# A change to a kernel

A Trainium2 kernel in Tile for eight cores. Each change is traced through the code before it is run; then its result is given, and at the end why.

## The inputs

From the reference program:

~~~python
D_MODEL = 1024
BATCH = 1
SEQ = 512
DEPTH = 2
N_META = 16
MLA_HEADS = 8
MLA_Q_RANK = 256
MLA_KV_RANK = 128
MLA_NOPE = 64
MLA_ROPE = 32
MLA_V = 64
ROPE_THETA = 10000.0
ATT_BLOCK = 128
DN_HEADS = 4
DN_DK = 128
DN_DV = 128
DN_CONV = 4
DN_CHUNK = 64
CV_CH = 512
CV_WIDTH = 31
D_FF = 2816
N_EXPERTS = 8
TOP_K = 2
D_FF_EXPERT = 1408
ALPHA = (2 * DEPTH) ** 0.25
BETA = (8 * DEPTH) ** -0.25
EPS = 1e-6
NEG_INF = -1e30
MLA_QK = MLA_NOPE + MLA_ROPE
DN_QKV = 2 * DN_HEADS * DN_DK + DN_HEADS * DN_DV
IN_SIZES = (MLA_Q_RANK, MLA_KV_RANK, MLA_ROPE, DN_QKV, DN_HEADS * DN_DV, DN_HEADS, DN_HEADS, CV_CH, CV_CH, D_MODEL, D_MODEL, D_MODEL)
IN_COLS = sum(IN_SIZES)
kernel_name = 'hybrid_gated_mla_deltanet_conformer_moe'
~~~

The reference program's inputs, by name, type and shape, before any split over the cores:

~~~text
x: bfloat16 [1, 512, 1024]
meta_tokens: bfloat16 [16, 1024]
w_in: bfloat16 [2, 1024, 6568]
mla_q_norm: bfloat16 [2, 256]
mla_w_uq: bfloat16 [2, 256, 768]
mla_kv_norm: bfloat16 [2, 128]
mla_w_ukv: bfloat16 [2, 128, 1024]
dn_conv_w: bfloat16 [2, 4, 1536]
dn_a_log: bfloat16 [2, 4]
dn_dt_bias: bfloat16 [2, 4]
dn_o_norm: bfloat16 [2, 128]
cv_dw_w: bfloat16 [2, 31, 512]
cv_dw_b: bfloat16 [2, 512]
cv_ln_g: bfloat16 [2, 512]
cv_ln_b: bfloat16 [2, 512]
w_br_mla: bfloat16 [2, 512, 1024]
w_br_dn: bfloat16 [2, 512, 1024]
w_br_cv: bfloat16 [2, 512, 1024]
w_mix_out: bfloat16 [2, 1024, 1024]
ln1_g: bfloat16 [2, 1024]
ln1_b: bfloat16 [2, 1024]
ln2_g: bfloat16 [2, 1024]
ln2_b: bfloat16 [2, 1024]
ffn_w_gate: bfloat16 [1, 1024, 2816]
ffn_w_up: bfloat16 [1, 1024, 2816]
ffn_w_down: bfloat16 [1, 2816, 1024]
moe_w_router: bfloat16 [1, 1024, 8]
moe_w_gate: bfloat16 [1, 8, 1024, 1408]
moe_w_up: bfloat16 [1, 8, 1024, 1408]
moe_w_down: bfloat16 [1, 8, 1408, 1024]
~~~

## The kernel

This version passes the check below. Parts that the changes do not touch are left out, as marked.

~~~python
import numpy as np
import ml_dtypes
import concourse.bass as bass
from concourse import mybir
BF = mybir.dt.bfloat16
HF = mybir.dt.float16
F32 = mybir.dt.float32
I32 = mybir.dt.int32
AF = mybir.ActivationFunctionType
OP = mybir.AluOpType
AX = mybir.AxisListType
G8 = [list(range(8))]
ALPHA = 4.0 ** 0.25
EPS = 1e-6
CORES = ("core_a", "core_b", "hbm")
O_Z, O_B, O_A, O_CA, O_CB, O_G = 1952, 2464, 2468, 2472, 2984, 3496
DBG = None
def input_shard_spec():
    return {
        "x": (None, CORES, None),
        "mla_w_uq": (None, None, CORES),
        "mla_w_ukv": (None, None, CORES),
        "ffn_w_gate": (None, None, CORES),
        "ffn_w_up": (None, None, CORES),
        "moe_w_gate": (None, CORES, None, None),
        "moe_w_up": (None, CORES, None, None),
        "moe_w_down": (None, CORES, None, None),
    }
def _consts():
    i = np.arange(128)
    ident = np.eye(128)
# ... lines 32 to 38 left out
    id2 = np.concatenate([np.tile(np.eye(64), (2, 1)), np.zeros((128, 64))], 1)
# ... lines 40 to 49 left out
    cs = np.zeros((8, 80, 32))
# ... lines 51 to 64 left out
        cs=cs.reshape(8 * 80, 32).astype(np.float32), eye=eye.astype(np.float32),
        io=np.broadcast_to(np.arange(1, 529), (128, 528)).astype(np.float16),
        valid=valid.reshape(256, 5).astype(np.float32),
    )
def kernel(tc, ins, outs):
    nc = tc.nc
    out = outs[0]
    V, S, P, T, Y = nc.vector, nc.scalar, nc.gpsimd, nc.tensor, nc.sync
    C = {k: nc.inline_tensor(v, name="c_" + k) for k, v in _consts().items()}
# ... lines 74 to 79 left out
    def drain(g):
        for _ in g:
            pass
    def zip_(*gs):
        gs = list(gs)
        while gs:
            for g in list(gs):
                try:
                    next(g)
                except StopIteration:
                    gs.remove(g)
            yield
    def merge(main, fill):
        for _ in main:
            next(fill, None)
            yield
    def delay(g, n):
        for _ in range(n):
            yield
        yield from g
    es = contextlib.ExitStack()
    with es:
        es.enter_context(tc.manual_schedule())
        cp = es.enter_context(tc.sbuf_pool(name="const", bufs=1))
        wp = es.enter_context(tc.sbuf_pool(name="wts", bufs=1))
        ap = es.enter_context(tc.sbuf_pool(name="act", bufs=1))
        pb = es.enter_context(tc.psum_pool(name="pb", bufs=2))
        ps = es.enter_context(tc.psum_pool(name="ps", bufs=1))
        pd = es.enter_context(tc.psum_pool(name="pd", bufs=3))
        def dn(dt=F32):
            return pd.tile([128, 512 if dt == F32 else 1024], dt, name="dn", tag="dn")
        def big():
            return pb.tile([128, 1024], F32, name="big", tag="big")
        def sm(dt=F32):
            return ps.tile([128, 512 if dt == F32 else 1024], dt, name="sm", tag="sm")
        def mm(o, l, r, st=True, sp=True):
            T.matmul(o, lhsT=l, rhs=r, start=st, stop=sp)
        def tap(name, a):
            if DBG == name:
                p, f = a.shape[0], a.free_size()
                P.dma_start(out=out[0, 0:p, 0:f], in_=a)
        x0 = ap.tile([80, 1024], BF, name="x0", tag="gR")
        Y.dma_start(out=x0[16:80, :], in_=ins["x"][0])
        Y.dma_start(out=x0[0:16, :], in_=ins["meta_tokens"][:, :])
        cm_ = cp.tile([128, 3, 128], BF, name="cm")
        S.dma_start(out=cm_[:], in_=C["cm"][:, :].rearrange("p (a b) -> p a b", a=3))
        identb, mneg, onesb = [cm_[:, i] for i in range(3)]
        cb = cp.tile([128, 8, 128], HF, name="cb")
        ident, ones, id2, sl, upi, b8, b32, b128 = [cb[:, i] for i in range(8)]
        cf = cp.tile([128, 4, 128], F32, name="cf")
        ut, msgn, onesf, idf = [cf[:, i] for i in range(4)]
        mt = cp.tile([128, 528], F32, name="mt")
        cst = cp.tile([80, 32], F32, name="cst")
        hot = cp.tile([128, 8], F32, name="hot")
        valid = cp.tile([128, 5], F32, name="valid")
        def load_consts():
            Y.dma_start(out=cb[:], in_=C["cb"][:, :].rearrange("p (a b) -> p a b", a=8))
            Y.dma_start(out=cst[:], in_=C["cs"][bass.ds(pid * 80, 80), :])
        def load_consts2():
            Y.dma_start(out=valid[:], in_=C["valid"][bass.ds(pid % 2 * 128, 128), :])
            Y.dma_start(out=cf[:], in_=C["cf"][:, :].rearrange("p (a b) -> p a b", a=4))
        def load_consts3():
            Y.dma_start(out=mt[:], in_=C["mt"][:, :])
            Y.dma_start(out=hot[:], in_=C["eye"][bass.ds(pid, 1), :].rearrange("o (p f) -> (o p) f", f=8))
        flight = []
        def wload(o, i):
            d = Y.dma_start(out=o, in_=i)
            if len(flight) >= 3:
                tc.add_manual_dep(d.ins, flight[-3].ins.name, mybir.DependencyInfo(mybir.DependencyClass.Sync, mybir.DependencyReason.DATA), reason="bounded prefetch")
            flight.append(d)
        def bc(a, n, ax):
            a = a.unsqueeze(ax)
            sh = list(a.shape)
            sh[ax] = n
            return a.to_broadcast(sh)
        def load_params():
            pr = ap.tile([128, 2, 128], BF, name="pr", tag="d_zg")
            prc = ap.tile([4, 2, 3, 128], BF, name="prc", tag="tb")
# ... lines 158 to 170 left out
            alog = cp.tile([128, 4], BF, name="alog")
# ... lines 172 to 174 left out
        ci = {nm: ap.tile([128, 292], HF, name="ci" + nm) for nm in "kqv"}
        hc = ap.tile([128, 560], HF, name="hc")
        hx = ap.tile([128, 8, 544], HF, name="hx")
        cgx = ap.tile([128, 4, 528], HF, name="cgx")
        cn = ap.tile([80, 512], HF, name="cn")
# ... lines 180 to 185 left out
        hres = ap.tile([128, 8, 80], F32, name="hres", tag="hres")
        hown = ap.tile([128, 8, 80], HF, name="hown", tag="hown")
# ... lines 188 to 194 left out
        def res0():
            for h in range(2):
                V.tensor_copy(hres[:, 4 * h:4 * h + 4, :], x0v[h])
        def gather(o, i):
            with tc.collective(replica_groups=G8, shared_outs=[o], sems=1) as cc:
                (r,) = cc.sems
                n = cc.remote_dma_broadcast_einops(o, i, remote_sem=r, repeat="R p f -> S p R f")
                cc.wait_inc(r, n, acquire=[o])
        def gather_tok(own, gx, pad=0):
            n0 = own.shape[2] - 64
            xv = gx[:, :, pad + 16:pad + 528].rearrange("p k (r x) -> p k r x", r=8)
            with tc.collective(replica_groups=G8, shared_outs=[xv], sems=1) as cc:
                n = cc.remote_dma_broadcast_einops(xv, own[:, :, n0:n0 + 64], remote_sem=cc.sems[0], repeat="R p k x -> S p k R x")
                cc.wait_inc(cc.sems[0], n, acquire=[xv])
            if n0:
                V.tensor_copy(gx[:, :, pad:pad + 16], own[:, :, 0:16])
            return gx
        def load_params2():
            pr = cp.tile([128, 2, 128], BF, name="pr2")
            P.memset(pr[:], 0.0)
            for i, n in enumerate(["cv_ln_g", "cv_ln_b"]):
                for l in range(2):
                    Y.dma_start(out=pr[4 * i:4 * i + 4, l, :].rearrange("q (r p) -> q r p", r=8),
                                in_=ins[n][l].rearrange("(r q p) -> q r p", r=8, q=4))
            for i, n in enumerate(["ln1_g", "ln1_b", "ln2_g", "ln2_b"]):
                Y.dma_start(out=pr[8 + 8 * i:16 + 8 * i, :, :], in_=ins[n][:, :].rearrange("l (a b) -> a l b", a=8))
            return pr
        def prep_params(l, pr, prc, alog):
# ... lines 223 to 226 left out
            prt = cp.tile([128, 34], F32, name=f"prt{l}")
            V.tensor_copy(prt[:, 0:12], pt[:, 128:140])
            V.tensor_copy(prt[:, 12:34], pt[:, 12:34])
            negA = cp.tile([128, 2], F32, name=f"negA{l}")
# ... lines 231 to 234 left out
        def prep_taps(prt, negA):
            dg = {}
            wst = cp.tile([128, 16, 64], HF, name="wst")
            for nm, pc in (("k", 4), ("q", 0), ("v", 8)):
                dg[nm] = cp.tile([128, 4, 128], HF, name="dg" + nm)
            def fill():
                for eng, nm, pc in ((V, "k", 4), (P, "q", 0), (P, "v", 8)):
                    for j in range(4):
                        eng.tensor_scalar(dg[nm][:, j, :], ident, prt[:, pc + j:pc + j + 1], None, op0=OP.mult)
                    if nm != "q":
                        yield
                for m in range(16):
                    P.tensor_scalar(wst[:, m, :], id2[:, 0:64], prt[:, 12 + m:13 + m], 0.5, op0=OP.mult, op1=OP.mult)
            return prt, negA, dg, wst, fill()
        def load_mixer_weights(l):
            w = ins["w_in"][l]
            W = {}
            kp = "(k p) n -> p k n"
            W["a"] = wp.tile([128, 8, 416], BF, name="wa")
            W["ba"] = wp.tile([128, 8, 2], BF, name="wba")
            def la():
                if l == 0:
                    Y.dma_start(out=W["a"][:], in_=w[:, 0:416].rearrange(kp, p=128))
                    return
                for k in range(0, 8, 2):
                    wload(W["a"][:, k:k + 2], w[k * 128:(k + 2) * 128, 0:416].rearrange(kp, p=128))
            def lc(nm, off):
                W[nm] = wp.tile([128, 8, 128], BF, name="w" + nm)
                wload(W[nm][:], w[:, bass.ds(pid // 2 * 128 + off, 128)].rearrange(kp, p=128))
# ... lines 264 to 272 left out
            W["uq"] = wp.tile([128, 2, 128], BF, name="wuq")
# ... lines 274 to 277 left out
            W["ukv"] = wp.tile([128, 128], BF, name="wukv")
# ... lines 279 to 281 left out
            W["cv"] = wp.tile([128, 8, 128], BF, name="wcv")
            wload(W["cv"][:, :, 0:64], w[:, bass.ds(pid * 64 + O_CA, 64)].rearrange(kp, p=128))
            wload(W["cv"][:, :, 64:128], w[:, bass.ds(pid * 64 + O_CB, 64)].rearrange(kp, p=128))
            W["g"] = wp.tile([128, 8, 3, 128], BF, name="wg")
# ... lines 286 to 289 left out
        def load_tail_weights(l):
            W = {}
            for n in ["cv", "mla", "dn"]:
                W[n] = wp.tile([128, 4, 1024], BF, name="wbr_" + n, tag="wbr_" + n)
                src = ins["w_br_" + n][l].rearrange("(q p) n -> q p n" if n == "dn" else "(r q p) n -> q r p n", q=4, **({} if n == "dn" else {"r": 8}))
                for q in range(4):
                    wload(W[n][:, q, :], src[q])
            W["mix"] = wp.tile([128, 8, 1024], BF, name="wmix", tag="wmix")
            src = ins["w_mix_out"][l].rearrange("(k p) n -> p k n", p=128)
            for k in range(8):
                wload(W["mix"][:, k, :], src[:, k, :])
            return W
        def rsq(src, n, nm, scale, eps=EPS):
            p = src.shape[0]
            x, y, w, r = [ap.tile([p, n], F32, name=t + nm) for t in ("rx", "ry", "rw", "rr")]
            x, y, w, r = x[:], y[:], w[:], r[:]
            V.tensor_scalar(x, src, 256.0 * scale, 256.0 * eps, op0=OP.mult, op1=OP.add)
            V.tensor_scalar(y.bitcast(I32), x.bitcast(I32), -0.5, float(0x5F3759DF), op0=OP.mult, op1=OP.add)
            V.tensor_tensor(w, x, y, op=OP.mult)
            V.tensor_tensor(r, w, y, op=OP.mult)
            V.scalar_tensor_tensor(y, r, -3.0, y, op0=OP.add, op1=OP.mult)
            V.scalar_tensor_tensor(w, r, -3.0, w, op0=OP.add, op1=OP.mult)
            V.tensor_tensor(r, w, y, op=OP.mult)
            V.scalar_tensor_tensor(y, r, -12.0, y, op0=OP.add, op1=OP.mult)
            return y
        def send(rx, src, pat, **kw):
            with tc.collective(replica_groups=G8, shared_outs=[rx[:]], sems=1) as cc:
                i_ = cc.remote_dma_broadcast_einops(rx[:], src, remote_sem=cc.sems[0], rearrange=pat, **kw)
                cc.wait_inc(cc.sems[0], i_, acquire=[rx[:]])
        TOK = "R (q p) S x -> S (R p) q x"
        def c_path(hown, W, PR):
# ... lines 321 to 323 left out
            ca = ap.tile([80, 416], F32, name="ca", tag="tg", bufs=2)
            V.tensor_copy(ca[:], c[0:80, 0:416])
            ss = ap.tile([80, 2], F32, name="ss")
            jk = ap.tile([80, 256], F32, name="jk", tag="tg", bufs=2)
            V.scalar_tensor_tensor(jk[:], ca[:, 0:256], 1.0 / 256, ca[:, 0:256], op0=OP.mult, op1=OP.mult, accum_out=ss[:, 0:1])
            V.scalar_tensor_tensor(jk[:, 0:128], ca[:, 256:384], 1.0 / 128, ca[:, 256:384], op0=OP.mult, op1=OP.mult, accum_out=ss[:, 1:2])
            t1 = ap.tile([80, 4, 16], F32, name="ropet")
# ... lines 331 to 346 left out
            cgo = ap.tile([128, 4, 80], HF, name="cgo")
# ... lines 348 to 352 left out
        def mixer(l, cpath, hx, W, WT, PR):
# ... lines 354 to 356 left out
            for n in ("mla", "cv"):
                rx[n] = ap.tile([128, 4, nt], HF, name="rx_" + n)
            rx["dn"] = ap.tile([128, 8, nt], HF, name="rx_dn")
            rx["g"] = ap.tile([128, 8, 3, nt], HF, name="rx_g")
            st = {"l": l}
            n3 = 288
            def to_rm(fn, t, src):
                fn(t[:, :, x0_:x0_ + 64], src[:, 0:512].rearrange("p (r x) -> p r x", r=8))
                if l == 0:
                    fn(t[:, :, 0:16], bc(src[:, 512:528], 8, 1))
            def proj(p, w, meta=True):
                for k in range(8):
                    mm(p[:, 0:512], w(k), hx[:, k, 32:544], k == 0, k == 7)
                    if k in (2, 5):
                        yield
                if meta:
                    for k in range(8):
                        mm(p[:, 512:528], w(k), hx[:, k, 16:32], k == 0, k == 7)
                yield
            def conformer():
                p = big()
                yield from proj(p, lambda k: W["cv"][:, k, :])
                tb = ap.tile([64, 528], F32, name="tb", tag="tb")
# ... lines 380 to 394 left out
                cR = ap.tile([64, 8, nt], HF, name="cR", tag="cR")
# ... lines 396 to 399 left out
            def gates():
                gR = ap.tile([128, 3, 8, nt], HF, name="gR", tag="gR")
                pend = None
                def fin(b, p):
                    tg = ap.tile([128, 528], F32, name="tg", tag="tg", bufs=2)
                    m_ = 528 if l == 0 else 512
                    S.activation(tg[:, 0:m_], p[:, 0:m_], AF.Tanh, scale=0.5)
                    yield
                    to_rm(lambda o, i: V.tensor_scalar(o, i, 0.5, 0.5, op0=OP.mult, op1=OP.add), gR[:, b], tg)
# ... lines 409 to 413 left out
            def mla():
# ... lines 415 to 421 left out
                qT = ap.tile([128, 528], HF, name="qT", tag="qT")
                V.tensor_tensor(qT[:], p[:, 0:528], mt[:], op=OP.mult)
                kT = ap.tile([128, 528], HF, name="kT", tag="kT")
# ... lines 425 to 436 left out
                vt = ap.tile([128, 5, 64], HF, name="vt")
                S.copy(vt[:, 0:4], p[:, 0:256].rearrange("p (c x) -> p c x", c=4))
                S.copy(vt[0:16, 4], p[0:16, 256:320])
                mR = ap.tile([64, 8, nt], HF, name="mR", tag="mR")
                def chunk(i):
# ... lines 442 to 452 left out
                    st_ = ap.tile([128, 3], F32, name="st", bufs=2)
                    V.reduce_max(st_[0:nq, 0:1], p[0:nq, 496:512 + n], axis=AX.X, negate=True)
                    yield
                    pr = ap.tile([128, 528], HF, name="pr_", tag="pr_", bufs=2)
# ... lines 457 to 467 left out
                    pts = ap.tile([128, 640], HF, name="pts", tag="pts", bufs=2)
# ... lines 469 to 488 left out
            def c3(t, n=96):
                return t[:, 0:3 * n].rearrange("p (c x) -> p c x", c=3)
            def dt(nm, n=96, p=96):
                return ap.tile([p, 3, n], HF, name="d_" + nm, tag="d_" + {"UT": "P2", "TT": "P2T", "G": "sv", "QT": "P4T", "N32": "sv", "MT": "kbe", "w": "vb", "N96": "sq"}.get(nm, nm))
            def dproj(w):
                p = dn()
                for k in range(8):
                    mm(p[:, 0:n3], w[:, k, :], hx[:, k, bass.ds(hoff, n3)], k == 0, k == 7)
                return p
            def silu(p, nm):
                t = ap.tile([128, n3], F32, name="d_th", tag="d_th", bufs=2)
                S.activation(t[:], p[:, 0:n3], AF.Tanh, scale=0.5)
                s = ap.tile([128, n3], HF, name="d_s" + nm, tag="d_s" + nm)
                V.scalar_tensor_tensor(s[:], t[:], 1.0, p[:, 0:n3], op0=OP.add, op1=OP.mult)
                return s
            def split(r, n):
                h_, l_ = ap.tile([96, n], HF, name=f"d_rh{n}"), ap.tile([96, n], HF, name=f"d_rl{n}")
                V.tensor_copy(h_[:], r)
                V.tensor_tensor(l_[:], r, h_[:], op=OP.subtract)
                return h_, l_
            def spread(p, h_, l_, o):
                for cc in range(3):
                    for t, s_ in ((h_, True), (l_, False)):
                        mm(p[:, cc * 96:(cc + 1) * 96], t[:, o + cc:o + cc + 1].to_broadcast([96, 128]), ident[0:96, 0:96], s_, not s_)
            m0, m1 = valid[:, 3:4], valid[:, 4:5]
            def zgate():
                p = dproj(W["z"])
                yield
                sz = silu(p, "z")
                zg = ap.tile([128, 3, n3], HF, name="d_zg", tag="d_zg")
                for i, m_ in ((0, m0), (1, m1)):
                    V.tensor_scalar(zg[:, i, :], sz[:], prt[:, 32:33], m_, op0=OP.mult, op1=OP.mult)
                st["zg"] = zg
                yield
            def dn_front():
# ... lines 524 to 527 left out
                bas = ap.tile([96, 3, 2], F32, name="d_bas")
# ... lines 529 to 531 left out
                d1 = ap.tile([96, 8, 3], F32, name="d_1")
# ... lines 533 to 547 left out
                def conv(nm):
                    p = dn()
                    for j in range(4):
                        mm(p[:, 0:n3], dgs[nm][:, j, :], ci[nm][:, 1 + j:1 + j + n3], j == 0, j == 3)
                    return p
                sk = silu(conv("k"), "k")
                sqk = ap.tile([128, n3], BF, name="d_qk", tag="d_N")
# ... lines 555 to 559 left out
                sqq = ap.tile([128, n3], BF, name="d_qq", tag="d_qq")
# ... lines 561 to 568 left out
                R = dn()
# ... lines 570 to 572 left out
                ssn = ap.tile([96, 6], F32, name="d_ssn")
# ... lines 574 to 579 left out
                cd = ap.tile([128, 3], F32, name="d_cd")
                V.tensor_tensor(kds, pg[0:96, 8:11], gc, op=OP.subtract)
                S.activation(cd[:], pg[:, 8:11], AF.Exp)
                EG = ap.tile([128, n3], HF, name="d_EG")
# ... lines 584 to 586 left out
                D = ap.tile([96, 3, 96], F32, name="d_D", tag="d_D")
# ... lines 588 to 594 left out
            def dn_core():
# ... lines 596 to 599 left out
                kn = ap.tile([128, n3], HF, name="d_kn")
                qn = ap.tile([128, n3], HF, name="d_qn")
# ... lines 602 to 608 left out
                def prod(pairs, m=96, n=96):
                    p = dn()
                    for cc in range(3):
                        for i, (a, b) in enumerate(pairs):
                            mm(p[0:m, cc * n:(cc + 1) * n], a if a is ident96 else a[:, cc, :], b[:, cc, :], i == 0, i == len(pairs) - 1)
                    return c3(p[0:m, :], n)
                def ev(p, nm, eng, n=96, m=96):
                    t = dt(nm, n, m)
                    S.copy(t[:], p) if eng is S else V.tensor_copy(t[:], p)
                    return t
                def msk(a, m, nm):
                    t = dt(nm)
                    V.tensor_tensor(t[:], a, bc(m[0:96, 0:96], 3, 1), op=OP.mult)
                    return t
                gml = ap.tile([96, 3, 96], F32, name="d_gml", tag="d_gml")
                for cc in range(3):
                    V.scalar_tensor_tensor(gml[:, cc, :], gm[:, cc, :], nb_[:, cc:cc + 1], sl[0:96, 0:96], op0=OP.mult, op1=OP.mult)
                N = dt("N")
# ... lines 627 to 631 left out
                E = msk(N[:], b8, "E")
                ET = msk(c3(pt[0:96, :]), b8, "ET")
                X, XT = dt("X"), dt("XT")
# ... lines 635 to 640 left out
                gmu = ap.tile([96, 3, 96], HF, name="d_gmu")
# ... lines 642 to 644 left out
                Z = ev(prod([(ident96, X), (P2T, X)]), "Z", S)
                ZT = ev(prod([(ident96, XT), (P2, XT)]), "ZT", V)
# ... lines 647 to 655 left out
                X = ev(prod([(ident96, Z), (P4T, Z)]), "X", S)
                XT = ev(prod([(ident96, ZT), (Z, P4T)]), "XT", V)
                yield
                E, ET = ev(prod([(XT, N32)]), "E", S), ev(prod([(N32, XT)]), "ET", V)
# ... lines 660 to 666 left out
                Z = ev(prod([(ident96, X), (ET, X)]), "Z", S)
                ZT = ev(prod([(ident96, XT), (X, ET)]), "ZT", V)
# ... lines 669 to 671 left out
                X = ev(prod([(ident96, Z), (E2T, Z)]), "X", S)
                XT = ev(prod([(ident96, ZT), (Z, E2T)]), "XT", V)
                yield
                E, ET = ev(prod([(XT, N96)]), "E", S), ev(prod([(N96, XT)]), "ET", V)
                yield
                qd = ap.tile([128, n3], HF, name="d_qd")
                V.tensor_tensor(qd[:], qn[:], EG[:], op=OP.mult)
                UT = ev(prod([(ident96, ET), (E, ET)]), "UT", V)
                yield
                XT = ev(prod([(ident96, XT), (X, UT)]), "TT", V)
# ... lines 682 to 688 left out
                MT = dt("MT", 128, 128)
                p = prod([(w, kd)], 128, 128)
                Sb = ap.tile([128, 128], HF, name="d_Sb", bufs=2)
# ... lines 692 to 694 left out
                QT = dt("QT", 96, 128)
# ... lines 696 to 699 left out
                for cc in (1, 2):
# ... lines 701 to 705 left out
                    Sb = ap.tile([128, 128], HF, name="d_Sb", bufs=2)
                    S.copy(Sb[:], sp_[:, 0:128])
                    yield
                Sg = ap.tile([128, 8, 128], HF, name="d_Sg", tag="tg", bufs=2)
                with tc.collective(replica_groups=G8, shared_outs=[Sg[:]], sems=1) as cc_:
                    i_ = cc_.remote_dma_broadcast_einops(Sg[:], Sb[:], remote_sem=cc_.sems[0], repeat="R p f -> S p R f")
                    cc_.wait_inc(cc_.sems[0], i_, acquire=[Sg[:]])
                pt = dn(HF)
                T.transpose(pt[:, 0:128], MT[:, 0, :], ident)
                T.transpose(pt[:, 128:256], MT[:, 1, :], ident)
                M01 = ap.tile([128, 2, 128], HF, name="d_M01")
# ... lines 717 to 722 left out
                G2 = ap.tile([128, 96], HF, name="d_G2")
# ... lines 724 to 732 left out
            def dn_out():
# ... lines 734 to 736 left out
                osq = ap.tile([128, n3], BF, name="d_osq", tag="d_qq")
                S.activation(osq[:], po[:, 0:n3], AF.Square)
                of = ap.tile([128, 2, n3], F32, name="d_of", tag="tb")
# ... lines 740 to 747 left out
                dR = ap.tile([128, 8, nt], HF, name="dR", tag="d_gml")
# ... lines 749 to 762 left out
        def ln_fm(xr, nt, gcol, bcol, prt, own_only=False):
            p = sm()
            for k in range(8):
                mm(p[:, 0:nt], onesf, xr[:, k, :], k == 0, k == 7)
            mu = ap.tile([128, 80], F32, name="lnmu")
            V.tensor_scalar(mu[:, 0:nt], p[:, 0:nt], 1.0 / 1024, None, op0=OP.mult)
            xc = ap.tile([128, 8, nt], F32, name="lnxc", tag="tb")
            V.tensor_tensor(xc[:], xr, bc(mu[:, 0:nt], 8, 1), op=OP.subtract)
            sq = ap.tile([128, 8, nt], BF, name="lnsq", tag="pts", bufs=2)
            S.activation(sq[:], xc[:], AF.Square)
            p = sm()
            for k in range(8):
                mm(p[:, 0:nt], onesb, sq[:, k, :], k == 0, k == 7)
            rs = rsq(p[:, 0:nt], nt, "ln", 1.0 / 1024)
            V.tensor_tensor(xc[:], xc[:], bc(rs, 8, 1), op=OP.mult)
            V.tensor_tensor(xc[:], xc[:], bc(prt[:, gcol:gcol + 8], nt, 2), op=OP.mult)
            ho = ap.tile([128, 8, nt], HF, name="hown", tag="hown")
            V.tensor_tensor(ho[:], xc[:], bc(prt[:, bcol:bcol + 8], nt, 2), op=OP.add)
            if own_only:
                return ho, None
            def residual():
                hr = ap.tile([128, 8, nt], F32, name="hres", tag="hres")
                V.tensor_tensor(hr[:], xc[:], bc(prt[:, bcol:bcol + 8], nt, 2), op=OP.add)
                return hr
            return ho, residual
        def m8(p, nt):
            return p[:].rearrange("p (m x) -> p m x", m=8)[:, :, 0:nt]
        def branch(rx, nt, W, b, n, src, big_):
            for m in range(8):
                for q in range(4):
                    mm(big_[:, m * 128:m * 128 + nt], W[n][:, q, m * 128:(m + 1) * 128], src[:, q, :], q == 0, q == 3)
                if m % 3 == 2:
                    yield
            yield
        def gated(rx, nt, b, p):
            t = ap.tile([128, 8, nt], F32, name=f"mg{b}", tag="tb" if b == 2 else "tg", bufs=1 if b == 2 else 2)
            V.tensor_tensor(t[:], m8(p, nt), rx["g"][:, :, b, :], op=OP.mult)
            return t
        def tail_pre(rx, nt, W, prt_, st):
# ... lines 802 to 811 left out
            mu = ap.tile([128, 80], F32, name="lnmu")
            S.mul(mu[:, 0:nt], p[:, 0:nt], 1.0 / 512)
            xc = ap.tile([128, 4, nt], F32, name="cvxc", tag="pr_", bufs=2)
            yield
            V.tensor_tensor(xc[:], cvt[:], bc(mu[:, 0:nt], 4, 1), op=OP.subtract)
            sq = ap.tile([128, 4, nt], BF, name="cvsq", tag="pts", bufs=2)
# ... lines 818 to 826 left out
            th = ap.tile([128, 4, nt], F32, name="cvth", tag="pr_", bufs=2)
            S.activation(th[:], xc[:], AF.Tanh, scale=0.5)
            V.tensor_scalar(th[:], th[:], 0.5, 0.5, op0=OP.mult, op1=OP.add)
            cvy = ap.tile([128, 4, nt], HF, name="cvy")
# ... lines 831 to 840 left out
        def tail_post(rx, nt, hres, W, st):
            dy = ap.tile([128, 4, nt], HF, name="dy")
# ... lines 843 to 847 left out
            mb = ap.tile([128, 8, nt], HF, name="mb", tag="pts", bufs=2)
# ... lines 849 to 853 left out
            xr = ap.tile([128, 8, nt], F32, name="xr", tag="gR")
# ... lines 855 to 857 left out
        W = next(g)
        load_consts()
        LP = load_params()
# ... lines 861 to 865 left out
        PRA = [prep_params(l, *LP) for l in range(2)]
# ... lines 867 to 870 left out
        WT = load_tail_weights(0)
        wgu = wp.tile([128, 2, 8, 352], BF, name="wgu", tag="wgu")
        for i, n in enumerate(["ffn_w_gate", "ffn_w_up"]):
            wload(wgu[:, i], ins[n][0].rearrange("(k p) n -> p k n", p=128))
        wdn = wp.tile([128, 22, 1024], BF, name="wdn", tag="wdn")
# ... lines 876 to 878 left out
        PRL = cp.tile([128, 2, 40], F32, name="prl")
# ... lines 880 to 882 left out
        hres = res()
        tap("h1", hres[:].rearrange("p k x -> p (k x)"))
        rh = ap.tile([128, 22, 80], HF, name="rh", tag="gR")
        for t in range(3):
# ... lines 887 to 889 left out
            for i in range(2):
                for k in range(8):
                    mm(p[0:f, i * 512:(i + 1) * 512], wgu[:, i, k, t * 128:t * 128 + f], hx[:, k, 32:544], k == 0, k == 7)
                for k in range(8):
                    mm(pm[0:f, i * 16:i * 16 + 16], wgu[:, i, k, t * 128:t * 128 + f], hx[:, k, 16:32], k == 0, k == 7)
            sg = ap.tile([128, 528], HF, name="sg", tag="cR")
            S.activation(sg[0:f, 0:512], p[0:f, 0:512], AF.Silu)
            S.activation(sg[0:f, 512:528], pm[0:f, 0:16], AF.Silu)
            hd = ap.tile([128, 8, 80], HF, name=f"hid{t}", tag=("qT", "kT", "mR")[t])
            V.tensor_tensor(hd[0:f, :, 16:80], sg[0:f, 0:512].rearrange("p (r x) -> p r x", r=8), p[0:f, 512:1024].rearrange("p (r x) -> p r x", r=8), op=OP.mult)
            V.tensor_tensor(hd[0:f, :, 0:16], bc(sg[0:f, 512:528], 8, 1), bc(pm[0:f, 16:32], 8, 1), op=OP.mult)
            d = rh[:, 8 * t:8 * t + nq, :]
            with tc.collective(replica_groups=G8, shared_outs=[d], sems=1) as cc:
                i_ = cc.remote_dma_broadcast_einops(d, hd[0:f], remote_sem=cc.sems[0], rearrange=TOK, sizes={"p": 16})
                cc.wait_inc(cc.sems[0], i_, acquire=[d])
        PR1 = prep_taps(*PRA[1])
        drain(PR1[4])
        p = big()
        for q in range(22):
            for m in range(8):
                mm(p[:, m * 128:m * 128 + 80], wdn[:, q, m * 128:(m + 1) * 128], rh[:, q, :], q == 0 and m % 4 == 0, q == 21 and m % 4 == 3)
        xr = ap.tile([128, 8, 80], F32, name="xr", tag="gR")
        V.scalar_tensor_tensor(xr[:], hres[:], ALPHA, m8(p, 80), op0=OP.mult, op1=OP.add)
        hown, res = ln_fm(xr[:], 80, 24, 32, PRL[:, 0])
        gather_tok(hown, hx, 16)
        hres = res()
        tap("h2", hres[:].rearrange("p k x -> p (k x)"))
        W = list(load_mixer_weights(1))[-1]
        WT = load_tail_weights(1)
        wr = wp.tile([128, 8, 8], BF, name="wr")
        wload(wr[:], ins["moe_w_router"][0].rearrange("(k p) e -> p k e", p=128))
        wmg = wp.tile([128, 2, 8, 1408], BF, name="wmg", tag="wdn")
        for i, n in enumerate(["moe_w_gate", "moe_w_up"]):
            src = ins[n][0, 0].rearrange("(k p) n -> p k n", p=128)
            for k in range(8):
                wload(wmg[:, i, k], src[:, k])
        rx, nt, st = mixer(1, c_path(hown, W, PR1), hx, W, WT, PR1)
        hown, res = tail_post(rx, nt, hres[:, :, 16:80], WT, st)
        pl = dn()
        for k in range(8):
            mm(pl[0:64, 0:8], hown[:, k, :], wr[:, k, :], k == 0, k == 7)
        pt = dn(HF)
        for k in range(8):
            T.transpose(pt[0:64, k * 128:(k + 1) * 128], hown[:, k, :], ident)
        r1 = ap.tile([64, 4], F32, name="rt")
        lg, l2, e1 = [ap.tile([64, 8], F32, name="lg" + n) for n in "abc"]
        gd = ap.tile([64, 8], HF, name="gd")
        V.tensor_copy(lg[:], pl[0:64, 0:8])
        xg = ap.tile([64, 1024], HF, name="xg", tag="tg", bufs=2)
        S.copy(xg[:, 0:512], pt[0:64, 0:512])
        V.tensor_copy(xg[:, 512:1024], pt[0:64, 512:1024])
        V.reduce_max(r1[:, 0:1], lg[:], axis=AX.X, negate=True)
        V.tensor_scalar(l2[:], lg[:], r1[:, 0:1], None, op0=OP.add)
        S.activation(e1[:], l2[:], AF.Exp)
# ... lines 944 to 950 left out
        V.scalar_tensor_tensor(gd[:], e1[:], r1[:, 3:4], l2[:], op0=OP.mult, op1=OP.mult)
        hxf = hx[:].rearrange("p k x -> p (k x)")
        xt = hxf[:, 0:4096].rearrange("p (q f) -> p q f", q=4)
        gx = ap.tile([128, 4, 8], HF, name="gx")
        with tc.collective(replica_groups=G8, shared_outs=[xt, gx[:]], sems=2) as cc:
            i1 = cc.remote_dma_broadcast_einops(xt, xg[:], remote_sem=cc.sems[0], repeat="R (q p) f -> S (R p) q f", sizes={"p": 16})
            i2 = cc.remote_dma_broadcast_einops(gx[:], gd[:], remote_sem=cc.sems[1], repeat="R (q p) f -> S (R p) q f", sizes={"p": 16})
            cc.wait_inc(cc.sems[0], i1, acquire=[xt])
            cc.wait_inc(cc.sems[1], i2, acquire=[gx[:]])
        hres = res()
        io = ap.tile([128, 528], HF, name="io", tag="qT")
        Y.dma_start(out=io[:], in_=C["io"][:, :])
        wmd = []
        src = ins["moe_w_down"][0, 0].rearrange("(k p) n -> p k n", p=128)
        for k, n in ((0, "mla"), (4, "dn"), (8, "cv")):
            t = wp.tile([128, 4, 1024], BF, name=f"wmd{k}", tag="wbr_" + n)
            for k2 in range(k, min(k + 4, 11)):
                wload(t[:, k2 - k], src[:, k2])
                wmd.append(t[:, k2 - k])
        gs = ap.tile([128, 4, 8], F32, name="gs")
        ge, se, cn_, ps_ = [ap.tile([128, 4], F32, name="g" + n) for n in "escp"]
        sh = ap.tile([128, 9], HF, name="gsh")
        V.tensor_tensor(gs[:], gx[:], bc(hot[:], 4, 1), op=OP.mult)
        V.reduce_sum(ge[:], gs[:], axis=AX.X)
        V.tensor_scalar(sh[:, 0:4], ge[:], 0.0, None, op0=OP.is_gt)
        V.memset(sh[:, 4:5], 0.0)
        for q in range(4):
            V.tensor_tensor(sh[:, 5 + q:6 + q], sh[:, 4 + q:5 + q], sh[:, q:q + 1], op=OP.add)
        p = dn()
        mm(p[:, 0:4], upi, sh[:, 0:4], True, False)
        mm(p[:, 0:4], ones, sh[:, 4:8], False, False)
        mm(p[:, 4:5], ones, sh[:, 8:9], False, True)
        V.tensor_tensor(ps_[:], p[:, 0:4], sh[:, 0:4], op=OP.mult)
        cnt = ap.tile([1, 1], I32, name="cnt")
        V.tensor_copy(cnt[:], p[0:1, 4:5])
        mo = wp.tile([128, 4736], HF, name="mo", tag="wgu")
        NS = 192
        hm = mo[:, 0:11 * NS].rearrange("p (t x) -> p t x", t=11)
        sel, selw = [mo[:, o:o + 4 * NS].rearrange("p (q x) -> p q x", q=4) for o in (11 * NS, 15 * NS)]
        selT = mo[:, 19 * NS:19 * NS + 1024].rearrange("p (c x) -> p c x", c=2)
        yr = wp.tile([128, 2, 8, 512], HF, name="yr", tag="wmix")
        yp, ry = yr[:, 0], yr[:, 1].rearrange("p r (m x) -> p r m x", m=8)
        yx = [wp.tile([128, 4, 512], HF, name=f"yx{i}", tag=t) for i, t in enumerate(("wa", "wg"))]
        for i in range(2):
            P.memset(yx[i][:], 0.0)
        def moe_pass(s0, n, first):
            cs = [(0, min(128, n))] + ([(128, n - 128)] if n > 128 else [])
            for q in range(4):
                V.tensor_scalar(sel[:, q, 0:n], io[:, s0:s0 + n], ps_[:, q:q + 1], None, op0=OP.is_equal)
            for q in range(4):
                P.tensor_scalar(selw[:, q, 0:n], sel[:, q, 0:n], ge[:, q:q + 1], None, op0=OP.mult)
            xs = ap.tile([128, 8, NS], HF, name="xs", tag="gR")
            for h in range(2):
                p = big()
                for k in range(4):
                    o = k // 2 * 512 + k % 2 * 256
                    for q in range(4):
                        mm(p[:, o:o + n], xt[:, q, (4 * h + k) * 128:(4 * h + k + 1) * 128], sel[:, q, 0:n], q == 0 , q == 3)
                for e in range(2):
                    (S.copy if e else V.tensor_copy)(xs[:, 4 * h + 2 * e:4 * h + 2 * e + 2, 0:n],
                                                     p[:, e * 512:(e + 1) * 512].rearrange("p (k x) -> p k x", k=2)[:, :, 0:n])
            for t in range(11):
                p = dn()
                for i in range(2):
                    for k in range(8):
                        mm(p[:, i * 256:i * 256 + n], wmg[:, i, k, t * 128:(t + 1) * 128], xs[:, k, 0:n], k == 0, k == 7)
                sg = ap.tile([128, NS], F32, name="sgm", tag="tg", bufs=2)
                S.activation(sg[:, 0:n], p[:, 0:n], AF.Silu)
                V.tensor_tensor(hm[:, t, 0:n], sg[:, 0:n], p[:, 256:256 + n], op=OP.mult)
                if t == 3:
                    for c, (c0, cn_) in enumerate(cs):
                        pt = sm(HF)
                        for q in range(4):
                            T.transpose(pt[0:cn_, q * 128:(q + 1) * 128], selw[:, q, c0:c0 + cn_], ident)
                        V.tensor_copy(selT[0:cn_, c, :].rearrange("s (r q x) -> s q r x", r=8, q=4), pt[0:cn_, 0:512].rearrange("s (q r x) -> s q r x", q=4, r=8))
            yy = [wp.tile([128, 1024], HF, name=f"yy{c}", tag=t) for c, t in enumerate(("wz", "wcv"))]
            for c, (c0, cn_) in enumerate(cs):
                p = big()
                for h in range(2):
                    for t in range(11):
                        mm(p[0:cn_, h * 512:(h + 1) * 512], hm[:, t, c0:c0 + cn_], wmd[t][:, h * 512:(h + 1) * 512], t == 0, t == 10)
                    (S.copy if h else V.tensor_copy)(yy[c][0:cn_, h * 512:(h + 1) * 512], p[0:cn_, h * 512:(h + 1) * 512])
            for m in range(8):
                p = dn()
                ym = yx[m // 4][:, m % 4, :]
                for c, (c0, cn_) in enumerate(cs):
                    mm(p[:], yy[c][0:cn_, m * 128:(m + 1) * 128], selT[0:cn_, c, :], c == 0, c == len(cs) - 1 and (not first or m % 2 == 1))
                if not first:
                    V.tensor_tensor(ym, p[:], ym, op=OP.add)
                elif m % 2:
                    V.tensor_tensor(yp[:, m, :], p[:], ym, op=OP.add)
                else:
                    mm(p[:], ident, ym, False, True)
                    S.copy(yp[:, m, :], p[:])
        nv = nc.values_load(cnt[0:1, 0:1], min_val=0, max_val=512)
        for s0, n in ((192, 192), (384, 128)):
            with tc.If(nv > s0):
                moe_pass(s0, n, False)
        moe_pass(0, 192, True)
        with tc.collective(replica_groups=G8, shared_outs=[ry], sems=4) as cc:
            for j in range(4):
                d = ry[:, :, 2 * j:2 * j + 2, :]
                i_ = cc.remote_dma_broadcast_einops(d, yp[:, 2 * j:2 * j + 2, :].rearrange("p m (s x) -> p m s x", s=8),
                                                    remote_sem=cc.sems[j], rearrange="R p m S x -> S p R m x")
                cc.wait_inc(cc.sems[j], i_, acquire=[d])
        p = dn()
        for r in range(8):
            mm(p[:], ident, ry[:, r].rearrange("p m x -> p (m x)"), r == 0, r == 7)
        xr = ap.tile([128, 8, 64], F32, name="xr", tag="gR")
        V.scalar_tensor_tensor(xr[:], hres[:], ALPHA, p[:].rearrange("p (m x) -> p m x", m=8), op0=OP.mult, op1=OP.add)
        ho, _ = ln_fm(xr[:], 64, 24, 32, PRL[:, 1], True)
        pt = sm(HF)
        for k in range(8):
            T.transpose(pt[0:64, k * 128:(k + 1) * 128], ho[:, k, :], ident)
        yo = ap.tile([64, 1024], BF, name="yo", tag="gR")
        V.tensor_copy(yo[:], pt[0:64, :])
        yg = wp.tile([64, 8, 1024], BF, name="yg", tag="wdn")
        gather(yg[:], yo[:])
        if DBG is None:
            for r in range(8):
                (Y if r % 2 else S).dma_start(out=out[0, r * 64:(r + 1) * 64, :], in_=yg[:, r, :])
~~~

## The check

Each version is built for the chip and then run in the instruction-level simulator with its race detector on. The run must end, and the outputs must be finite and agree with the reference within bounds. A version can fail by a data race, a semaphore race, a deadlock, NaN or inf, wrong values, a read of memory that it has not written, or a refusal by the build. The simulator fills memory that was never written with NaN and refuses most reads of bytes that still belong to an earlier tile. Tile gives a tile its slot at its first write; tiles of one tag take their slots in the order in which the code first writes them, while other ready work may be reordered; a deadlock over slots is found when the kernel is built.

## Change 1, to the kernel above

~~~diff
--- before.py
+++ after.py
@@ -967,6 +967,10 @@
             for k2 in range(k, min(k + 4, 11)):
                 wload(t[:, k2 - k], src[:, k2])
                 wmd.append(t[:, k2 - k])
+        gbt = []
+        for n, t in (("ln2_g", "wq"), ("ln2_b", "wv")):
+            gbt.append(wp.tile([64, 1024], BF, name="bc_" + n, tag=t))
+            wload(gbt[-1][:], ins[n][1].partition_broadcast(64))
         gs = ap.tile([128, 4, 8], F32, name="gs")
         ge, se, cn_, ps_ = [ap.tile([128, 4], F32, name="g" + n) for n in "escp"]
         sh = ap.tile([128, 9], HF, name="gsh")
@@ -983,89 +987,97 @@
         V.tensor_tensor(ps_[:], p[:, 0:4], sh[:, 0:4], op=OP.mult)
         cnt = ap.tile([1, 1], I32, name="cnt")
         V.tensor_copy(cnt[:], p[0:1, 4:5])
-        mo = wp.tile([128, 4736], HF, name="mo", tag="wgu")
-        NS = 192
-        hm = mo[:, 0:11 * NS].rearrange("p (t x) -> p t x", t=11)
-        sel, selw = [mo[:, o:o + 4 * NS].rearrange("p (q x) -> p q x", q=4) for o in (11 * NS, 15 * NS)]
-        selT = mo[:, 19 * NS:19 * NS + 1024].rearrange("p (c x) -> p c x", c=2)
+        mo = wp.tile([128, 4800], HF, name="mo", tag="wgu")
+        mt_ = wp.tile([128, 2816], HF, name="mt_", tag="wa")
+        xs_ = wp.tile([128, 2560], HF, name="xs", tag="wg")
+        yy = [wp.tile([128, 1024], HF, name=f"yy{c}", tag=t) for c, t in enumerate(("wz", "wcv", "wk"))]
         yr = wp.tile([128, 2, 8, 512], HF, name="yr", tag="wmix")
         yp, ry = yr[:, 0], yr[:, 1].rearrange("p r (m x) -> p r m x", m=8)
-        yx = [wp.tile([128, 4, 512], HF, name=f"yx{i}", tag=t) for i, t in enumerate(("wa", "wg"))]
-        for i in range(2):
-            P.memset(yx[i][:], 0.0)
         def moe_pass(s0, n, first):
-            cs = [(0, min(128, n))] + ([(128, n - 128)] if n > 128 else [])
+            cs = [(c, min(128, n - c)) for c in range(0, n, 128)]
+            hm = mo[:, 0:11 * n].rearrange("p (t x) -> p t x", t=11)
+            sel = mo[:, 11 * n:15 * n].rearrange("p (q x) -> p q x", q=4)
+            selT = mt_[:, 0:512 * len(cs)].rearrange("p (c x) -> p c x", c=len(cs))
+            selw = mt_[:, 1536:1536 + 4 * n].rearrange("p (q x) -> p q x", q=4)
+            xs = xs_[:, 0:8 * n].rearrange("p (k x) -> p k x", k=8)
             for q in range(4):
-                V.tensor_scalar(sel[:, q, 0:n], io[:, s0:s0 + n], ps_[:, q:q + 1], None, op0=OP.is_equal)
+                V.tensor_scalar(sel[:, q, :], io[:, s0:s0 + n], ps_[:, q:q + 1], None, op0=OP.is_equal)
             for q in range(4):
-                P.tensor_scalar(selw[:, q, 0:n], sel[:, q, 0:n], ge[:, q:q + 1], None, op0=OP.mult)
-            xs = ap.tile([128, 8, NS], HF, name="xs", tag="gR")
-            for h in range(2):
-                p = big()
-                for k in range(4):
-                    o = k // 2 * 512 + k % 2 * 256
+                P.tensor_scalar(selw[:, q, :], sel[:, q, :], ge[:, q:q + 1], None, op0=OP.mult)
+            kb = 2 if n <= 256 else 1
+            for e in range(8 // kb):
+                p = dn()
+                for j in range(kb):
+                    k = e * kb + j
                     for q in range(4):
-                        mm(p[:, o:o + n], xt[:, q, (4 * h + k) * 128:(4 * h + k + 1) * 128], sel[:, q, 0:n], q == 0 , q == 3)
-                for e in range(2):
-                    (S.copy if e else V.tensor_copy)(xs[:, 4 * h + 2 * e:4 * h + 2 * e + 2, 0:n],
-                                                     p[:, e * 512:(e + 1) * 512].rearrange("p (k x) -> p k x", k=2)[:, :, 0:n])
+                        mm(p[:, j * 256:j * 256 + n], xt[:, q, k * 128:(k + 1) * 128], sel[:, q, :], q == 0, q == 3)
+                pv = p[:, 0:512].rearrange("p (j x) -> p j x", j=kb)[:, :, 0:n]
+                (S.copy if e % 2 else V.tensor_copy)(xs[:, e * kb:(e + 1) * kb, :], pv)
             for t in range(11):
                 p = dn()
-                for i in range(2):
+                gp, up = (p[:, 0:n], p[:, 256:256 + n]) if n <= 256 else (p[:, 0:n], dn()[:, 0:n])
+                for i, o in enumerate((gp, up)):
                     for k in range(8):
-                        mm(p[:, i * 256:i * 256 + n], wmg[:, i, k, t * 128:(t + 1) * 128], xs[:, k, 0:n], k == 0, k == 7)
-                sg = ap.tile([128, NS], F32, name="sgm", tag="tg", bufs=2)
-                S.activation(sg[:, 0:n], p[:, 0:n], AF.Silu)
-                V.tensor_tensor(hm[:, t, 0:n], sg[:, 0:n], p[:, 256:256 + n], op=OP.mult)
+                        mm(o, wmg[:, i, k, t * 128:(t + 1) * 128], xs[:, k, :], k == 0, k == 7)
+                sg = ap.tile([128, n], F32, name="sgm", tag="tg", bufs=2)
+                S.activation(sg[:], gp, AF.Silu)
+                V.tensor_tensor(hm[:, t, :], sg[:], up, op=OP.mult)
                 if t == 3:
-                    for c, (c0, cn_) in enumerate(cs):
+                    for c, (c0, nc_) in enumerate(cs):
                         pt = sm(HF)
                         for q in range(4):
-                            T.transpose(pt[0:cn_, q * 128:(q + 1) * 128], selw[:, q, c0:c0 + cn_], ident)
-                        V.tensor_copy(selT[0:cn_, c, :].rearrange("s (r q x) -> s q r x", r=8, q=4), pt[0:cn_, 0:512].rearrange("s (q r x) -> s q r x", q=4, r=8))
-            yy = [wp.tile([128, 1024], HF, name=f"yy{c}", tag=t) for c, t in enumerate(("wz", "wcv"))]
-            for c, (c0, cn_) in enumerate(cs):
-                p = big()
+                            T.transpose(pt[0:nc_, q * 128:(q + 1) * 128], selw[:, q, c0:c0 + nc_], ident)
+                        V.tensor_copy(selT[0:nc_, c, :].rearrange("s (r q x) -> s q r x", r=8, q=4),
+                                      pt[0:nc_, 0:512].rearrange("s (q r x) -> s q r x", q=4, r=8))
+            for c, (c0, nc_) in enumerate(cs):
                 for h in range(2):
+                    p = dn()
                     for t in range(11):
-                        mm(p[0:cn_, h * 512:(h + 1) * 512], hm[:, t, c0:c0 + cn_], wmd[t][:, h * 512:(h + 1) * 512], t == 0, t == 10)
-                    (S.copy if h else V.tensor_copy)(yy[c][0:cn_, h * 512:(h + 1) * 512], p[0:cn_, h * 512:(h + 1) * 512])
+                        mm(p[0:nc_, :], hm[:, t, c0:c0 + nc_], wmd[t][:, h * 512:(h + 1) * 512], t == 0, t == 10)
+                    (S.copy if h else V.tensor_copy)(yy[c][0:nc_, h * 512:(h + 1) * 512], p[0:nc_, :])
             for m in range(8):
                 p = dn()
-                ym = yx[m // 4][:, m % 4, :]
-                for c, (c0, cn_) in enumerate(cs):
-                    mm(p[:], yy[c][0:cn_, m * 128:(m + 1) * 128], selT[0:cn_, c, :], c == 0, c == len(cs) - 1 and (not first or m % 2 == 1))
+                for c, (c0, nc_) in enumerate(cs):
+                    mm(p[:], yy[c][0:nc_, m * 128:(m + 1) * 128], selT[0:nc_, c, :], c == 0, c == len(cs) - 1)
                 if not first:
-                    V.tensor_tensor(ym, p[:], ym, op=OP.add)
-                elif m % 2:
-                    V.tensor_tensor(yp[:, m, :], p[:], ym, op=OP.add)
+                    V.tensor_tensor(yp[:, m, :], p[:], yp[:, m, :], op=OP.add)
                 else:
-                    mm(p[:], ident, ym, False, True)
-                    S.copy(yp[:, m, :], p[:])
-        nv = nc.values_load(cnt[0:1, 0:1], min_val=0, max_val=512)
-        for s0, n in ((192, 192), (384, 128)):
-            with tc.If(nv > s0):
-                moe_pass(s0, n, False)
+                    (V.tensor_copy if m % 2 else S.copy)(yp[:, m, :], p[:])
         moe_pass(0, 192, True)
+        idA = ap.tile([128, 128], F32, name="idA", tag="kT")
+        V.tensor_scalar(idA[:], idf, ALPHA, None, op0=OP.mult)
+        pf = big()
+        for k in range(8):
+            mm(pf[0:64, k * 128:(k + 1) * 128], hres[:, k, :], idA[:], k % 4 == 0, False)
+        with tc.If(nc.values_load(cnt[0:1, 0:1], min_val=0, max_val=512) > 192):
+            moe_pass(192, 320, False)
         with tc.collective(replica_groups=G8, shared_outs=[ry], sems=4) as cc:
             for j in range(4):
                 d = ry[:, :, 2 * j:2 * j + 2, :]
                 i_ = cc.remote_dma_broadcast_einops(d, yp[:, 2 * j:2 * j + 2, :].rearrange("p m (s x) -> p m s x", s=8),
                                                     remote_sem=cc.sems[j], rearrange="R p m S x -> S p R m x")
                 cc.wait_inc(cc.sems[j], i_, acquire=[d])
-        p = dn()
-        for r in range(8):
-            mm(p[:], ident, ry[:, r].rearrange("p m x -> p (m x)"), r == 0, r == 7)
-        xr = ap.tile([128, 8, 64], F32, name="xr", tag="gR")
-        V.scalar_tensor_tensor(xr[:], hres[:], ALPHA, p[:].rearrange("p (m x) -> p m x", m=8), op0=OP.mult, op1=OP.add)
-        ho, _ = ln_fm(xr[:], 64, 24, 32, PRL[:, 1], True)
-        pt = sm(HF)
-        for k in range(8):
-            T.transpose(pt[0:64, k * 128:(k + 1) * 128], ho[:, k, :], ident)
+        for m in range(8):
+            for r in range(8):
+                mm(pf[0:64, m * 128:(m + 1) * 128], ry[:, r, m, :], ident, False, m % 4 == 3 and r == 7)
+        bs = ap.tile([64, 2, 6], F32, name="bs")
+        mv = ap.tile([64, 2], F32, name="mv")
+        for h in range(2):
+            V.bn_stats(bs[:, h, :], pf[0:64, h * 512:(h + 1) * 512])
+        V.bn_aggr(mv[:], bs[:])
+        xn = hxf[0:64, 0:2048].bitcast(F32)
         yo = ap.tile([64, 1024], BF, name="yo", tag="gR")
-        V.tensor_copy(yo[:], pt[0:64, :])
-        yg = wp.tile([64, 8, 1024], BF, name="yg", tag="wdn")
-        gather(yg[:], yo[:])
+        yg = wp.tile([64, 2, 8, 512], BF, name="yg", tag="wdn")
+        V.scalar_tensor_tensor(xn, pf[0:64, :], mv[:, 0:1], gbt[0][:], op0=OP.subtract, op1=OP.mult)
+        rs = rsq(mv[:, 1:2], 1, "f", 1.0)
+        for h in range(2):
+            hs = slice(h * 512, (h + 1) * 512)
+            V.scalar_tensor_tensor(yo[:, hs], xn[:, hs], rs[:, 0:1], gbt[1][:, hs], op0=OP.mult, op1=OP.add)
+        with tc.collective(replica_groups=G8, shared_outs=[yg[:]], sems=2) as cc:
+            i_ = [cc.remote_dma_broadcast_einops(yg[:, h], yo[:, h * 512:(h + 1) * 512], remote_sem=cc.sems[h], repeat="R p f -> S p R f") for h in range(2)]
+            for h in range(2):
+                cc.wait_inc(cc.sems[h], i_[h], acquire=[yg[:, h]])
         if DBG is None:
-            for r in range(8):
-                (Y if r % 2 else S).dma_start(out=out[0, r * 64:(r + 1) * 64, :], in_=yg[:, r, :])
+            for h in range(2):
+                for r in range(0, 8, 2):
+                    (S if r % 4 else Y).dma_start(out=out[0, r * 64:(r + 2) * 64, h * 512:(h + 1) * 512].rearrange("(r p) f -> p r f", r=2), in_=yg[:, h, r:r + 2, :])
~~~

### Trace

1. Hunks in order.
 - Loads: `gbt`, two [64,1024] BF tiles on tags "wq" and "wv", through `wload`.
 - Scratch: `mo` grows to 4800, `mt_` takes "wa", `xs_` takes "wg", and `yy` is hoisted to three tiles on "wz", "wcv", "wk". `yx` and its memsets go.
 - `moe_pass`: views sized by n, dn banks instead of `big`, `yp` accumulated in place.
 - Control: pass (0,192) runs first, then one If with (192,320).
 - Residual: `idA` on "kT"; `pf = big()` is opened before the If and closed after the exchange.
 - Tail: `bn_stats`, `xn` over `hxf`, `rsq`, `yo`, `yg` as [64,2,8,512] with two semaphores, and eight output DMAs.

2. Slot sizes, bytes per partition.
 - "wgu" was 2·8·352·2 = 11264; `mo` is 9600.
 - "wa" was 8·416·2 = 6656; `mt_` is 5632.
 - "wg" was 8·3·128·2 = 6144; `xs_` is 5120.
 - The [128,8,128] weights are 2048, as are `yy` and `gbt`.
 - "kT" held 1280 (`hid1`); `idA` is 512.
 - `sgm` at n=320 is 1280, against 2112 for "tg". `yg` is 16384, against 45056 for "wdn".
 - New small tiles (`bs`, `mv`, four `rsq` tiles) are a few hundred bytes. The calls naming `lc("k")`, `lc("q")` and `lc("v")` are left out, but `name="w" + nm` gives those tags.

3. Views in `moe_pass`. For n=192, hm is 0:2112, sel 2112:2880, selT 0:1024 and selw 1536:2304. For n=320, hm is 0:3520, sel 3520:4800, selT 0:1536 and selw 1536:2816; xs reaches 2560. Each ends inside its tile. Does the second pass's hm (0:3520) clobber the first pass's sel? Yes in bytes, but both are views of the one tile `mo`, so the tracked write-after-read edges order it after the first pass's readers.

4. Gather products. n=192 gives kb=2, e=0..3, with outputs at columns 0:192 and 256:448 of one bank. The j=1 start clears the bits of the whole bank, but j=0 has finished its four q steps, and the Trainium skill's PSUM page says that bits are cleared, not data. `pv` is [128,2,192], matching `xs[:, 2e:2e+2, :]`. n=320 gives kb=1, e=0..7, `pv` [128,1,320]. Columns 448:512 are never read.

5. Gate and up. For n=320 they take two dn tiles per t out of three slots: t=0 uses A, B; t=1 uses C, A. A is free once the Silu has read gate 0, which needs only gate 0's matmuls; nothing later is needed to release it. The last, t=10, has the same shape. At t==3 `sm(HF)` has its own pool; chunks are 128, 128 and 64, and `selT[0:64, 2, :]` is written over exactly the rows that the last product reads.

6. Down projection and scatter. For c=2, `hm[:, t, 256:320]` gives p[0:64, 512], copied to `yy[2][0:64]`, and the scatter contracts over those 64 rows. For c=0,1 all 128 rows are written (64 for c=1 at n=192, matching `nc_`). Start is c==0, stop the last c. `V.tensor_tensor(yp, p, yp)` has one PSUM input.

7. Is `yp` read before it is written? `moe_pass(0, 192, True)` writes all eight m unconditionally, by `V.tensor_copy` or `S.copy`, before the If. Slot indices are covered: io[0:192] holds 1..192 and io[192:512] holds 193..512, so every rank up to 512 is selected once. A core with count ≤192 skips only empty slots. `yy[2]` is touched only inside the If.

8. `pf` group. PSUM holds two `big` tiles (4 banks), one sm and three dn, eight in all. k=0 and k=4 carry start, one per bank; k=1..3 find cleared bits in their columns and overwrite, setting them. Later the `ry` matmuls run with start False on the same 64 partitions, adding r=0..7 to the residual; stop falls at m=3 and m=7, r=7. Could the If spoil the open group? Everything inside uses dn() or sm(), in other banks, and no later start touches `pf`'s banks. The fp32 residual and fp16 `ry` products both accumulate in fp32.

9. Orientation. `hres[:, k, :]` is [128 features, 64 tokens]; times `idA` it yields [64 tokens, 128 features] scaled by ALPHA. `ry[:, r, m, :]` is also [128,64]. Feature order m·128+f agrees on both sides. The rows of `cf` are left out, but `idf` is named as the fp32 identity.

10. Normalisation. Each `bn_stats` reads 512 columns, one bank; `bn_aggr` over two sets gives mean and variance. Is scale 1.0 right in `rsq`? Its input becomes 256(var+eps); the two steps return 16 times the inverse root of that, which is 1/sqrt(var+eps). The old path passed the sum of squares with 1/1024, so 1.0 fits a variance. The result is (pf−mean)·g·rs+b. The old columns 24 and 32 were ln2_g and ln2_b for layer 1, the rows that `ins[n][1]` loads. `gbt` is fully written by its DMAs.

11. `xn` is `hxf[0:64, 0:2048].bitcast(F32)`, 1024 fp32 over the bytes of `xt`. Can a peer still write there? The only transfer into `xt` at this stage was closed by `cc.wait_inc(cc.sems[0], i1, acquire=[xt])`, and no later collective targets hx. The local readers, the gather matmuls in both passes, feed yp, then ry, then pf, so this write follows them. The row is 4352 halves, even, so the fp32 view divides.

12. VectorE operands: `pf[0:64]`, `mv`, `gbt`, `xn` and `yo` all start at partition 0, and no instruction has two PSUM tensors, so the start-quadrant hang condition on the Trainium skill's VectorE page is not met. GpSimd's `P.tensor_scalar` touches only `sel`, `selw` and `ge`, all SBUF.

13. Final exchange. Each `yg[:, h]` is [64,8,512] and has its own semaphore, sent once and waited once with `acquire=[yg[:, h]]`. No increment can serve the other wait. The "wdn" bytes last held `wmg`; `shared_outs=[yg[:]]` guards the peers as it names the whole tile. Output: h=0, r=0 writes rows 0:128, columns 0:512, from [64,2,512]; r=6 writes 384:512. The eight pieces are disjoint and cover 512×1024.

14. Removed waits: the `yx` memsets leave with every reader of `yx`, and the old `gR` xs and xr leave with theirs. `cnt` is still written before `values_load`.

15. Weighing: no printed line yields a fault. The riskiest new access is `pf` held open across the If; it is closed by the single start per bank (`k % 4 == 0`) and by the passes using only dn and sm banks. What remains open is builder acceptance of the widening bitcast and the left-out lines. The forecast is a pass.

Verdict before the run: it passes the check (chance of passing: 82 in 100).

### Result

The version passed the check.

## Why change 1 passed

A near version deadlocked:

~~~text
concourse.bass_interp.DeadlockException: Deadlock detected!
Tile big_3331 (needed by I-3322, BassTileConditionalBlock from kernel.py::1052) is waiting for a slot of tag 'big' (without tag= or offset=, a tile's tag is its name) of pool 'pb' (bufs=2); only 1 of that tag's slots is held (by big_3299), but this control-flow block can't start until as many are free as its body uses.
If the tiles on a line above must be live at the same time, raise bufs= for their tag or give some of them another tag.
[cut]
~~~

From that version to this one:

~~~diff
--- before.py
+++ after.py
@@ -1006,21 +1006,21 @@
                 P.tensor_scalar(selw[:, q, :], sel[:, q, :], ge[:, q:q + 1], None, op0=OP.mult)
             kb = 2 if n <= 256 else 1
-            for h in range(0, 8, 2 * kb):
-                p = big()
-                for e in range(2):
-                    for j in range(kb):
-                        k = h + e * kb + j
-                        for q in range(4):
-                            mm(p[:, e * 512 + j * 256:e * 512 + j * 256 + n], xt[:, q, k * 128:(k + 1) * 128], sel[:, q, :], q == 0, q == 3)
-                    pv = p[:, e * 512:(e + 1) * 512].rearrange("p (j x) -> p j x", j=kb)[:, :, 0:n]
-                    (S.copy if e else V.tensor_copy)(xs[:, h + e * kb:h + (e + 1) * kb, :], pv)
+            for e in range(8 // kb):
+                p = dn()
+                for j in range(kb):
+                    k = e * kb + j
+                    for q in range(4):
+                        mm(p[:, j * 256:j * 256 + n], xt[:, q, k * 128:(k + 1) * 128], sel[:, q, :], q == 0, q == 3)
+                pv = p[:, 0:512].rearrange("p (j x) -> p j x", j=kb)[:, :, 0:n]
+                (S.copy if e % 2 else V.tensor_copy)(xs[:, e * kb:(e + 1) * kb, :], pv)
             for t in range(11):
-                p, uo = (dn(), 256) if n <= 256 else (big(), 512)
-                for i in range(2):
+                p = dn()
+                gp, up = (p[:, 0:n], p[:, 256:256 + n]) if n <= 256 else (p[:, 0:n], dn()[:, 0:n])
+                for i, o in enumerate((gp, up)):
                     for k in range(8):
-                        mm(p[:, i * uo:i * uo + n], wmg[:, i, k, t * 128:(t + 1) * 128], xs[:, k, :], k == 0, k == 7)
+                        mm(o, wmg[:, i, k, t * 128:(t + 1) * 128], xs[:, k, :], k == 0, k == 7)
                 sg = ap.tile([128, n], F32, name="sgm", tag="tg", bufs=2)
-                S.activation(sg[:], p[:, 0:n], AF.Silu)
-                V.tensor_tensor(hm[:, t, :], sg[:], p[:, uo:uo + n], op=OP.mult)
+                S.activation(sg[:], gp, AF.Silu)
+                V.tensor_tensor(hm[:, t, :], sg[:], up, op=OP.mult)
                 if t == 3:
                     for c, (c0, nc_) in enumerate(cs):
~~~

The easiest place to break was the If. `pf = big()` is opened before `with tc.If(`, and its last readers, `V.bn_stats` and the `V.scalar_tensor_tensor` into `xn`, come after the exchange that follows the If. So `pf` holds one of the two "big" slots for the whole block.

The deciding rule comes from the message: the block "can't start until as many are free as its body uses".

In the near version `moe_pass(192, 320, False)` with `kb = 1` called `big()` four times in `for h in range(0, 8, 2 * kb)`. It called it eleven more times through `(big(), 512)`. The message names one slot held, by `big_3299`, while `big_3331` waits; that is `pf`, the only "big" tile in the printed code written before the If and read after it. The other slot is free, so by the message the body uses both. The block waits for `pf`, and `pf` is released only by instructions after the block.

In the passing version both places use `p = dn()` and `dn()[:, 0:n]`, and the down projection also uses `dn()`. The body therefore asks for no "big" slot. The last dn tiles written before the If are the first pass's eight scatter tiles, and their only readers (`V.tensor_copy` or `S.copy` into `yp`) come before it, so their slots come free. `pf` keeps its banks, and one start per bank, `k % 4 == 0`, leaves the sum intact.

On a chip. No chip run of this version is shown, and a pass in the simulator leaves that open.

The trace in hindsight. Step 8, repeated in step 15, decided it: `pf` stays open across the If while "Everything inside uses dn() or sm()". It asked only whether the If could spoil the accumulation. Step 5 counted the dn slots inside the pass; the block's demand for "big" slots while `pf` is held, which the near version failed on, was never asked.

Step 2 is false: "1280, against 2112 for "tg"". `gated` also puts a [128, 8, nt] F32 tile on "tg"; at 80 tokens that is 8·80·4 = 2560. 1280 fits either way.

Step 10's match of columns 24 and 32 to layer 1 rests partly on the left-out fill of `PRL`; step 9's `idf` rests on left-out `cf` rows. The pass settles, for the builder and simulator, step 15's doubt about the bitcast.

To carry over. When a PSUM tile is opened before a Tile If and last read after it, count the slots of its tag that the body uses, and check that with the held one they fit within bufs.
